# A change to a kernel

A Trainium2 kernel in raw Bass for eight cores. Each change is traced through the code before it is run; then its result is given, and at the end why.

## The inputs

From the reference program:

~~~python
D_MODEL = 1024
BATCH = 8
SEQ = 2048
DEPTH = 1
MLA_HEADS = D_MODEL // 128
QK_NOPE_DIM = 64
QK_ROPE_DIM = 32
V_HEAD_DIM = 64
Q_LORA_RANK = 3 * D_MODEL // 8
KV_LORA_RANK = D_MODEL // 4
MLA_WIDTH = MLA_HEADS * V_HEAD_DIM
CONV_CHANNELS = D_MODEL - MLA_WIDTH
CONV_WIDTH = 31
ROPE_THETA = 10000.0
Q_BLOCK = 128
N_EXPERTS = 16
CAPACITY_FACTOR = 2
D_FF_EXPERT = 2 * D_MODEL
IN_COLS = Q_LORA_RANK + KV_LORA_RANK + QK_ROPE_DIM + 2 * CONV_CHANNELS
DEEPNORM_ALPHA = (2.0 * DEPTH) ** 0.25
DEEPNORM_BETA = (8.0 * DEPTH) ** -0.25
LN_EPS = 1e-5
RMS_EPS = 1e-6
def setup_inputs(seed: int = 0) -> dict:
    key = jax.random.key(seed)
    ks = jax.random.split(key, 24)
    f32 = jnp.float32
    L = DEPTH
    def nrm(k, shape, scale):
        return jax.random.normal(k, shape, f32) * scale
    def gain(k, shape):
        return 1.0 + 0.02 * jax.random.normal(k, shape, f32)
    x = jax.random.normal(ks[0], (BATCH, SEQ, D_MODEL), f32)
    offsets = jax.random.randint(ks[1], (BATCH, 1), 0, 64, dtype=jnp.int32)
    positions = jnp.arange(SEQ, dtype=jnp.int32)[None, :] + offsets
    return {
        "x": x,
        "positions": positions,
        "emb_ln_g": gain(ks[2], (D_MODEL,)),
        "emb_ln_b": nrm(ks[3], (D_MODEL,), 0.02),
        "w_in": nrm(ks[4], (L, D_MODEL, IN_COLS), D_MODEL ** -0.5),
        "q_norm_g": gain(ks[5], (L, Q_LORA_RANK)),
        "w_qb": nrm(ks[6], (L, Q_LORA_RANK, MLA_HEADS * (QK_NOPE_DIM + QK_ROPE_DIM)), Q_LORA_RANK ** -0.5),
        "kv_norm_g": gain(ks[7], (L, KV_LORA_RANK)),
        "w_kvb": nrm(ks[8], (L, KV_LORA_RANK, MLA_HEADS * (QK_NOPE_DIM + V_HEAD_DIM)), KV_LORA_RANK ** -0.5),
        "conv_w": nrm(ks[9], (L, CONV_WIDTH, CONV_CHANNELS), CONV_WIDTH ** -0.5),
        "conv_b": nrm(ks[10], (L, CONV_CHANNELS), 0.02),
        "conv_ln_g": gain(ks[11], (L, CONV_CHANNELS)),
        "conv_ln_b": nrm(ks[12], (L, CONV_CHANNELS), 0.02),
        "w_o": nrm(ks[13], (L, MLA_WIDTH + CONV_CHANNELS, D_MODEL), D_MODEL ** -0.5 * DEEPNORM_BETA),
        "ln1_g": gain(ks[14], (L, D_MODEL)),
        "ln1_b": nrm(ks[15], (L, D_MODEL), 0.02),
        "w_router": nrm(ks[16], (L, D_MODEL, N_EXPERTS), D_MODEL ** -0.5),
        "w_gate": nrm(ks[17], (L, N_EXPERTS, D_MODEL, D_FF_EXPERT), D_MODEL ** -0.5),
        "w_up": nrm(ks[18], (L, N_EXPERTS, D_MODEL, D_FF_EXPERT), D_MODEL ** -0.5),
        "w_down": nrm(ks[19], (L, N_EXPERTS, D_FF_EXPERT, D_MODEL), D_FF_EXPERT ** -0.5 * DEEPNORM_BETA),
        "ln2_g": gain(ks[20], (L, D_MODEL)),
        "ln2_b": nrm(ks[21], (L, D_MODEL), 0.02),
    }
~~~

## The kernel

This version passes the check below. Parts that the changes do not touch are left out, as marked.

~~~python
import contextlib
import numpy as np
import ml_dtypes
import concourse.bass as bass
import concourse.mybir as mybir
from concourse.bass_utils import run_bass_kernel_spmd
F32 = mybir.dt.float32
BF16 = mybir.dt.bfloat16
I32 = mybir.dt.int32
AF = mybir.ActivationFunctionType
ALU = mybir.AluOpType
AX = mybir.AxisListType
S = 2048
D = 1024
NT = 16
H = 8
# ... lines 17 to 31 left out
class Arena:
# ... lines 33 to 40 left out
    def alloc(self, name, shape, dtype):
        esz = 2 if dtype == BF16 else 4
        nbytes = esz
        for d_ in shape[1:]:
            nbytes *= d_
        nbytes = (nbytes + 63) // 64 * 64
        for i, (lo, hi) in enumerate(self.free):
            if hi - lo >= nbytes:
                self.free[i] = (lo + nbytes, hi)
                self.n += 1
                t = self.nc.alloc_sbuf_tensor_at("%s_%d" % (name, self.n), list(shape), dtype, offset=lo)
                self.live[id(t)] = (lo, lo + nbytes)
                return t
        raise RuntimeError("SBUF arena out of memory for %s (%d bytes) free=%s" % (name, nbytes, self.free))
    def release(self, *tiles):
        for t in tiles:
            self.pending.append(self.live.pop(id(t)))
# ... lines 58 to 69 left out
def build():
    nc = bass.Bass("TRN2", target_bir_lowering=False)
    ar = Arena(nc)
    st = contextlib.ExitStack()
    def sem(name):
        return st.enter_context(nc.semaphore(name))
    def din(name, shape, dtype=F32):
        return nc.dram_tensor(name, list(shape), dtype, kind="ExternalInput").ap()
# ... lines 78 to 107 left out
    out_d = nc.dram_tensor("out", [S, D], F32, kind="ExternalOutput").ap()
    macc = nc.dram_tensor("moe_acc", [S, D], F32).ap()
    wgu_s = nc.dram_tensor("w_gu_bf16", [len(PRE), 128, 16 * FG], BF16).ap()
    wd_s = nc.dram_tensor("w_down_bf16", [len(PRE), 128, FPC * D], BF16).ap()
    pst = [nc.alloc_psum_tensor("ps%d" % i, [128, 1024], F32) for i in range(4)]
    def bank(i):
        return pst[i // 2][:, (i % 2) * 512:(i % 2 + 1) * 512]
    def bankb(i):
        return pst[i // 2].bitcast(BF16)[:, (i % 2) * 1024:(i % 2 + 1) * 1024]
# ... lines 117 to 119 left out
    def ln_tiles(nm, nrot):
        return [dict(st=ar.alloc(nm + "st", [128, 2, 6], F32), mv=ar.alloc(nm + "mv", [128, 2], F32), sd=ar.alloc(nm + "sd", [128, 1], F32),
                     rs=ar.alloc(nm + "rs", [128, 1], F32), nm=ar.alloc(nm + "nm", [128, 1], F32)) for _ in range(nrot)]
    def ln_free(lst):
        for d_ in lst:
            ar.release(d_["st"], d_["mv"], d_["sd"], d_["rs"], d_["nm"])
    identf = ar.alloc("identf", [128, 128], F32)
    identb = ar.alloc("identb", [128, 128], BF16)
    onesf = ar.alloc("onesf", [128, 128], F32)
# ... lines 129 to 132 left out
    gmat = ar.alloc("gmat", [128, 128], F32)
    epsln = ar.alloc("epsln", [128, 1], F32)
    epsrms = ar.alloc("epsrms", [128, 1], F32)
    wq_f = ar.alloc("wq_f", [128, 3, 768], F32)
# ... lines 137 to 147 stand in the diff
    rt1 = ar.alloc("rt1", [128, 512], F32)
    rti = ar.alloc("rti", [128, 512], I32)
    rsc = [ar.alloc("rsc", [128, 512], F32) for _ in range(2)]
    invf = ar.alloc("invf", [128, 1], F32)
    cw = ar.alloc("cw", [128, 4 * 31], F32)
    Dg = ar.alloc("Dg", [128, 4 * 31, 128], BF16)
    hT = ar.alloc("hT", [128, 8, S], BF16)
    g0a = ar.alloc("g0", [128, D], F32)
    b0a = ar.alloc("b0", [128, D], F32)
    NR1 = 6
    xta = [ar.alloc("xt", [128, D], F32) for _ in range(NR1)]
# ... lines 159 to 165 stand in the diff
    def cast_chunks(e, lo, hi):
        for i in range(lo, hi):
            e.dma_start(out=wgu_s[i], in_=wgu_d[PRE[i]]).then_inc(precast, 16)
            e.dma_start(out=wd_s[i], in_=wd_d[PRE[i]]).then_inc(precast, 16)
# ... lines 170 to 176 left out
    def row_loads(passes, p):
        return 16 * sum(len(range(p, NT, ring)) for ring in passes if p < ring)
    ld_xa = ld_row
    st_rope = sem("st_rope")
    pool_c = sem("pool_const")
    dve_wp = sem("dve_wprep")
# ... lines 183 to 187 left out
    dve_hb = sem("dve_hb")
    act_sin = sem("act_sin")
# ... lines 190 to 192 left out
    act_hT = sem("act_hT")
    pool_g = sem("pool_gain")
    pe_tr = sem("pe_hbT")
    def sp_s0(e):
# ... lines 197 to 200 left out
        e.dma_start(out=wq_f[:], in_=wqb_d.rearrange("(k p) f -> p k f", p=128)).then_inc(ld_w, 16)
# ... lines 202 to 206 left out
        e.dma_start(out=cw[:], in_=cw_d).then_inc(ld_cw, 16)
        e.dma_start(out=g0a[:], in_=g0_d).then_inc(ld_g0, 16)
        e.dma_start(out=b0a[:], in_=b0_d).then_inc(ld_g0, 16)
        for t in range(NR1):
# ... lines 211 to 224 stand in the diff
        e.memset(onesf[:], 1.0).then_inc(pool_c, 1)
        e.memset(onesb[:], 1.0).then_inc(pool_c, 1)
        e.memset(epsln[:], LN_EPS).then_inc(pool_c, 1)
        e.memset(epsrms[:], RMS_EPS).then_inc(pool_c, 1)
        e.wait_ge(ld_g0, 32)
        for t in range(NT):
            xt = xta[t % NR1]
            e.wait_ge(act_xn, t + 1)
            e.tensor_tensor(out=xt[:], in0=xt[:], in1=g0a[:], op=ALU.mult).then_inc(pool_g, 1)
    def dve_s0(e):
        e.wait_ge(ld_w, 64)
# ... lines 236 to 245 stand in the diff
            e.tensor_scalar(out=Wk2[:, k, :, :], in0=src[:, :, 0:64], scalar1=sc, scalar2=None, op0=ALU.mult).then_inc(dve_wp, 1)
            e.tensor_scalar(out=Wv[:, k, :, :], in0=src[:, :, 64:128], scalar1=sc, scalar2=None, op0=ALU.mult).then_inc(dve_wp, 1)
        e.wait_ge(ld_pos, 32)
        e.tensor_copy(out=ang[:], in_=pos_i[:]).then_inc(dve_rr, 1)
        e.wait_ge(dve_rr, 1)
        e.tensor_scalar(out=ang[:], in0=ang[:], scalar1=invf[:], scalar2=None, op0=ALU.mult).then_inc(dve_rr, 1)
        for i, shift in enumerate((0.0, PI / 2.0)):
            n = 2 + 10 * i
            e.wait_ge(dve_rr, n)
            e.tensor_scalar(out=rt0[:], in0=ang[:], scalar1=shift, scalar2=1.0 / TWO_PI, op0=ALU.add, op1=ALU.mult).then_inc(dve_rr, 1)
# ... lines 256 to 259 left out
            if i > 0:
                e.wait_ge(act_sin, i)
            e.tensor_scalar(out=rt1[:], in0=ang[:], scalar1=shift, scalar2=None, op0=ALU.add).then_inc(dve_rr, 1)
            e.wait_ge(dve_rr, n + 4)
            e.scalar_tensor_tensor(out=rt1[:], in0=rt0[:], scalar=-TWO_PI, in1=rt1[:], op0=ALU.mult, op1=ALU.add).then_inc(dve_rr, 1)
# ... lines 265 to 267 left out
            e.scalar_tensor_tensor(out=rt1[:], in0=rt0[:], scalar=-TWO_PI, in1=rt1[:], op0=ALU.mult, op1=ALU.add).then_inc(dve_rr, 1)
# ... lines 269 to 271 left out
            e.scalar_tensor_tensor(out=rt1[:], in0=rt0[:], scalar=TWO_PI, in1=rt1[:], op0=ALU.mult, op1=ALU.add).then_inc(dve_rr, 1)
# ... lines 273 to 276 left out
        for m in range(4):
            e.tensor_tensor(out=Dg[:, m * 31:(m + 1) * 31, :], in0=identb[:].unsqueeze(1).to_broadcast([128, 31, 128]),
                            in1=cw[:, m * 31:(m + 1) * 31].unsqueeze(2).to_broadcast([128, 31, 128]), op=ALU.mult).then_inc(dve_dg, 1)
        e.wait_ge(ld_g0, 32)
        for it in range(NT + 2):
# ... lines 282 to 296 left out
            if 0 <= t < NT:
                p = t % NR1
                e.wait_ge(pool_g, t + 1)
                if t >= NR1:
                    e.wait_ge(pe_tr, t - NR1 + 1)
                e.tensor_tensor(out=hb[p][:], in0=xta[p][:], in1=b0a[:], op=ALU.add).then_inc(dve_hb, 1)
    def act_s0(e):
        e.wait_ge(pool_c, 4)
        for i in range(2):
            e.wait_ge(dve_rr, 12 + 10 * i)
            e.activation(out=rsc[i][:], in_=rt1[:], func=AF.Sin).then_inc(act_sin, 1)
        for it in range(NT + 3):
            t = it
            if t < NT:
                T = lnA[t % NR1]
                e.wait_ge(dve_ag, t + 1)
                e.activation(out=T["sd"][:], in_=T["mv"][:, 1:2], func=AF.Ln, bias=epsln[:], scale=1.0).then_inc(act_ln, 1)
                e.wait_ge(act_ln, t + 1)
                e.activation(out=T["rs"][:], in_=T["sd"][:], func=AF.Exp, scale=-0.5).then_inc(act_rs, 1)
            t = it - 1
            if 0 <= t < NT:
# ... lines 318 to 320 left out
                e.activation(out=xta[p][:], in_=xta[p][:], func=AF.Identity, bias=T["nm"][:], scale=T["rs"][:]).then_inc(act_xn, 1)
            t = it - 3
            if 0 <= t < NT:
                e.wait_ge(pe_tr, t + 1)
                e.activation(out=hT[:, :, t * 128:(t + 1) * 128], in_=bankb(t % 2).rearrange("p (k c) -> p k c", c=128), func=AF.Copy).then_inc(act_hT, 1)
    def pe_s0(e):
        e.wait_ge(ld_const, 64)
        for t in range(NT):
            e.wait_ge(dve_hb, t + 1)
            if t >= 2:
                e.wait_ge(act_hT, t - 1)
# ... lines 332 to 338 stand in the diff
    convT = ar.alloc("convT", [128, 4, S], BF16)
    hcp = ar.alloc("hcp", [128, 4, S + 30], BF16)
    cb = ar.alloc("cb", [128, 4], F32)
    clg = ar.alloc("clg", [128, 4], F32)
    clb = ar.alloc("clb", [128, 4], F32)
    sig = [ar.alloc("sig", [128, 512], F32) for _ in range(2)]
    yc = [ar.alloc("yc", [128, 4, 512], F32) for _ in range(2)]
    ysq = [ar.alloc("ysq", [128, 512], F32) for _ in range(2)]
    cmean = [ar.alloc("cmean", [128, 512], F32) for _ in range(2)]
    cm2 = [ar.alloc("cm2", [128, 512], F32) for _ in range(2)]
    crstd = [ar.alloc("crstd", [128, 512], F32) for _ in range(2)]
    ctmp = [ar.alloc("ctmp", [128, 512], F32) for _ in range(2)]
# ... lines 351 to 364 left out
    def sp_s1(e):
        gate(e, end_s0)
# ... lines 367 to 369 left out
    def pool_s1(e):
# ... lines 371 to 373 left out
        e.memset(hcp[:, :, S + 15:S + 30], 0.0).then_inc(pool_edge, 1)
# ... lines 375 to 379 left out
    def pe_s1(e):
        gate(e, end_s0)
        e.wait_ge(ld_wc, 16)
        for it in range(16):
# ... lines 384 to 394 left out
        for i in range(17):
# ... lines 396 to 403 left out
            if i >= 1:
# ... lines 405 to 411 left out
                e.matmul(bank(s1 + 1), lhsT=onesf[:], rhs=ysq[j % 2][:], start=(m == 0), stop=(m == 3)).then_inc(pe_stat, 1)
    def act_s1(e):
        gate(e, end_s0)
        for it in range(16):
# ... lines 416 to 420 left out
        for i in range(19):
            if i < 16:
# ... lines 423 to 429 left out
                e.activation(out=ysq[i % 2][:], in_=bank(i % 2), func=AF.Square, bias=cb[:, m:m + 1], scale=1.0).then_inc(act_ysq, 1)
            if i >= 6 and (i - 6) % 4 == 0:
                b = (i - 6) // 4
                e.wait_ge(dve_nb, 3 * b + 3)
                e.activation(out=crstd[b % 2][:], in_=cm2[b % 2][:], func=AF.Ln, bias=epsln[:], scale=1.0).then_inc(act_cln, 1)
                e.wait_ge(act_cln, b + 1)
                e.activation(out=crstd[b % 2][:], in_=crstd[b % 2][:], func=AF.Exp, scale=-0.5).then_inc(act_crs, 1)
                for m in range(4):
                    n = 4 * b + m
                    e.wait_ge(pool_cm, n + 1)
                    e.activation(out=convT[:, m, b * 512:(b + 1) * 512], in_=ctmp[m % 2][:], func=AF.Silu, bias=clb[:, m:m + 1], scale=clg[:, m:m + 1]).then_inc(act_silu, 1)
    def dve_s1(e):
        gate(e, end_s0)
        for it in range(16):
# ... lines 444 to 446 left out
        for b in range(4):
            s1 = 4 + (b % 2) * 2
            pb = b % 2
            e.wait_ge(pe_stat, 4 * b + 4)
            e.tensor_scalar(out=cmean[pb][:], in0=bank(s1), scalar1=1.0 / 512.0, scalar2=None, op0=ALU.mult).then_inc(dve_nb, 1)
            e.wait_ge(dve_nb, 3 * b + 1)
            e.tensor_tensor(out=cm2[pb][:], in0=cmean[pb][:], in1=cmean[pb][:], op=ALU.mult).then_inc(dve_nb, 1)
            e.wait_ge(dve_nb, 3 * b + 2)
            e.scalar_tensor_tensor(out=cm2[pb][:], in0=bank(s1 + 1), scalar=1.0 / 512.0, in1=cm2[pb][:], op0=ALU.mult, op1=ALU.subtract).then_inc(dve_nb, 1)
            for m in range(4):
# ... lines 457 to 459 left out
                e.tensor_tensor(out=ctmp[m % 2][:], in0=yc[pb][:, m, :], in1=cmean[pb][:], op=ALU.subtract).then_inc(dve_sub, 1)
    end_s1 = [(act_silu, 16), (pe_stat, 16), (dve_sub, 16), (pool_cm, 16)]
    ar.release(wc, hcp, cw, cb, clg, clb, Dg, *sig, *yc, *ysq, *cmean, *cm2, *crstd, *ctmp)
    ar.flush()
# ... lines 464 to 657 stand in the diff
    rec = [ar.alloc("rec", [128, 4], F32) for _ in range(2)]
    wo = ar.alloc("wo", [128, 8, D], BF16)
    ld_wo = sem("ld_wo")
# ... lines 661 to 666 left out
    def pe_s3(e):
        gate(e, end_s2)
        for i in range(NST + 1):
            if i < NST:
                h, qb, kp = i // 32, (i // 8) % 4, i % 8
                if i >= 2:
# ... lines 673 to 679 stand in the diff
                h, g, kp = j // 32, j // 8, j % 8
                O = bank(4 + g % 2).rearrange("p (q c) -> p q c", c=128)
                e.wait_ge(act_p, j + 1)
                if kp == 0 and g >= 2:
                    e.wait_ge(dve_o, g - 1)
                for half in range(2):
                    kt = kp * 2 + half
                    for qt in range(4):
                        i_ = e.matmul(O[:, qt, 0:65], lhsT=ptb[j % 3][:, half * 512 + qt * 128:half * 512 + (qt + 1) * 128], rhs=vaug[:, kt, h, :],
                                      start=(kt == 0 and qt == 0), stop=(kt == 15), skip_group_check=True)
                i_.then_inc(pe_pv, 1)
    def pool_s3(e):
        gate(e, end_s2)
        e.dma_start(out=wo[:], in_=wo_d.rearrange("(k p) f -> p k f", p=128)).then_inc(ld_wo, 16)
        cast_chunks(e, 11, len(PRE))
    def act_s3(e):
        gate(e, end_s2)
        for i in range(NST):
# ... lines 698 to 700 left out
            e.activation(out=ptb[i % 3][:], in_=pst[i % 2][:], func=AF.Exp, scale=SCALE).then_inc(act_p, 1)
    def dve_s3(e):
        gate(e, end_s2)
        for g in range(32):
            h, qb = divmod(g, 4)
# ... lines 706 to 709 left out
            for qt in range(4):
                i_ = e.tensor_scalar(out=attn_tok[:, qb * 4 + qt, h * 64:(h + 1) * 64], in0=O[:, qt, 0:64], scalar1=rec[g % 2][:, qt:qt + 1], scalar2=None, op0=ALU.mult)
# ... lines 712 to 726 left out
    def act_s4(e):
        gate(e, end_s3)
        for t in range(NT):
            e.wait_ge(pe_at, t + 1)
            e.activation(out=attnT[:, :, t * 128:(t + 1) * 128], in_=bankb(t % 2)[:, 0:512].rearrange("p (k c) -> p k c", c=128), func=AF.Copy).then_inc(act_at, 1)
# ... lines 732 to 793 left out
    def sp_s5(e):
        gate(e, end_s4)
        for dst, src in ((g0, g0_d), (b0, b0_d)):
            e.dma_start(out=dst[:], in_=src).then_inc(ld_s5, 16)
        e.dma_start(out=wr[:], in_=wr_d.rearrange("(k p) f -> p k f", p=128)).then_inc(ld_s5, 16)
        for dst, src in ((g1, g1_d), (b1, b1_d), (g1pk, g1pk_d), (b1pk, b1pk_d)):
            e.dma_start(out=dst[:], in_=src).then_inc(ld_s5, 16)
# ... lines 801 to 808 left out
    def pool_s5(e):
        gate(e, end_s4)
        e.wait_ge(dve_p5, 7)
        for it in range(2, NT + 6):
# ... lines 813 to 818 left out
            if 0 <= t < NT:
# ... lines 820 to 825 left out
                e.tensor_tensor(out=r_[:], in0=r_[:], in1=b1[:], op=ALU.add).then_inc(pool_r, 1)
    def pe_s5(e):
# ... lines 828 to 834 left out
        for it in range(2, NT + 7):
            t = it - 2
            if 0 <= t < NT:
                if t >= 2:
                    e.wait_ge(dve_z, 2 * (t - 1))
                for half in range(2):
                    pw = bank(2 * (t % 2) + half)
                    hs = slice(half * 512, (half + 1) * 512)
                    for k in range(8):
                        src = attnT[:, k, t * 128:(t + 1) * 128] if k < 4 else convT[:, k - 4, t * 128:(t + 1) * 128]
# ... lines 845 to 856 left out
            if 0 <= t < NT:
# ... lines 858 to 863 left out
                e.matmul(lgb[p], lhsT=onesf[0:1, :], rhs=brow[:], start=False, stop=True).then_inc(pe_lg, 1)
    def act_s5(e):
        gate(e, end_s4)
        for it in range(NT + 8):
            t = it
            if t < NT:
                T = lnB[t % NRL]
                e.wait_ge(dve_bag, t + 1)
                e.activation(out=T["sd"][:], in_=T["mv"][:, 1:2], func=AF.Ln, bias=epsln[:], scale=1.0).then_inc(act_bln, 1)
                e.wait_ge(act_bln, t + 1)
                e.activation(out=T["rs"][:], in_=T["sd"][:], func=AF.Exp, scale=-0.5).then_inc(act_brs, 1)
            t = it - 4
            if 0 <= t < NT:
                T = lnC[t % NRL]
                e.wait_ge(dve_cag, t + 1)
                e.activation(out=T["sd"][:], in_=T["mv"][:, 1:2], func=AF.Ln, bias=epsln[:], scale=1.0).then_inc(act_cl, 1)
                e.wait_ge(act_cl, t + 1)
                e.activation(out=T["rs"][:], in_=T["sd"][:], func=AF.Exp, scale=-0.5).then_inc(act_crs5, 1)
            t = it - 1
            if 0 <= t < NT:
# ... lines 884 to 886 left out
                e.activation(out=xt[:], in_=xt[:], func=AF.Identity, bias=T["nm"][:], scale=T["rs"][:]).then_inc(act_bxn, 1)
            t = it - 5
            if 0 <= t < NT:
# ... lines 890 to 892 left out
                e.activation(out=z[:], in_=z[:], func=AF.Identity, bias=T["nm"][:], scale=T["rs"][:]).then_inc(act_zn, 1)
            t = it - 6
            if 0 <= t < NT:
                e.wait_ge(act_zn, t + 1)
                e.activation(out=h1b[:, t, :], in_=zt[t % NRZ][:], func=AF.Copy).then_inc(act_h1b, 1)
# ... lines 898 to 900 left out
                e.activation(out=h1T[t % 2][:], in_=pst[2][:], func=AF.Copy).then_inc(act_h1T, 1)
            t = it - 7
            if 0 <= t < NT:
# ... lines 904 to 907 left out
                e.activation(out=sex[p][:], in_=lgb[p], func=AF.Exp, bias=nmx[p][:], scale=1.0).then_inc(act_se, 1)
    def dve_s5(e):
# ... lines 910 to 925 left out
        for it in range(NT + 8):
# ... lines 927 to 936 left out
            if 0 <= t < NT:
# ... lines 938 to 944 left out
                for half in range(2):
                    hs = slice(half * 512, (half + 1) * 512)
                    e.wait_ge(pe_wo, 2 * t + half + 1)
                    e.tensor_tensor(out=z[:, hs], in0=xt[:, hs], in1=bank(2 * (t % 2) + half), op=ALU.add).then_inc(dve_z, 1)
# ... lines 949 to 968 left out
            if 0 <= t < NT:
# ... lines 970 to 975 left out
                e.tensor_reduce(out=ssum[p][:], in_=sex[p][:], axis=AX.X, op=ALU.add).then_inc(dve_sm, 1)
# ... lines 977 to 1028 left out
    def dve_s6(e):
# ... lines 1030 to 1036 left out
        for i in range(1, NBIS + 1):
# ... lines 1038 to 1040 left out
            e.tensor_scalar(out=junk[:], in0=A8[:], scalar1=cand[:], scalar2=None, op0=ALU.is_ge, op1=ALU.add, accum_out=cnt[:]).then_inc(dve_tk, 1)
# ... lines 1042 to 1046 left out
            e.tensor_tensor(out=thr[:], in0=thr[:], in1=dlt[:], op=ALU.add).then_inc(dve_tk, 1)
            e.wait_ge(dve_tk, n + 4)
            e.tensor_scalar(out=cand[:], in0=thr[:], scalar1=step * 0.5, scalar2=None, op0=ALU.add).then_inc(dve_tk, 1)
# ... lines 1050 to 1061 left out
        e.tensor_copy(out=ahl[:].rearrange("p (t e) c -> p t e c", e=E)[:, :, :, 2:4], in_=tp[:].unsqueeze(2).to_broadcast([128, NT, E, 2])).then_inc(dve_tk, 1)
# ... lines 1063 to 1296 left out
        for it in range(NT + 1):
# ... lines 1298 to 1313 left out
        for it in range(NT + 2):
# ... lines 1315 to 1385 left out
def _consts():
# ... lines 1387 to 1390 left out
    half = 16
# ... lines 1392 to 1439 left out
    cores = list(range(8))
# ... lines 1441 to 1444 left out
~~~

## The check

Each version is built for the chip and then run in the instruction-level simulator with its race detector on. The run must end, and the outputs must be finite and agree with the reference within bounds. A version can fail by a data race, a semaphore race, a deadlock, NaN or inf, wrong values, a read of memory that it has not written, or a refusal by the build. The simulator fills memory that was never written with NaN and refuses most reads of bytes that still belong to an earlier tile.

## Change 1, to the kernel above

~~~diff
--- before.py
+++ after.py
@@ -137,11 +137,12 @@
     wkv_f = ar.alloc("wkv_f", [128, 2, 1024], F32)
     qg = ar.alloc("qg", [128, 3], F32)
     kvg = ar.alloc("kvg", [128, 2], F32)
-    Wq2 = ar.alloc("Wq2", [128, 3, 8, 128], BF16)
+    Wqn = ar.alloc("Wqn", [128, 3, 8, 64], BF16)
+    Wqr = ar.alloc("Wqr", [128, 3, 2, 2, 2, 2, 32], BF16)
     Wk2 = ar.alloc("Wk2", [128, 2, 8, 64], BF16)
     Wv = ar.alloc("Wv", [128, 2, 8, 64], BF16)
-    cosT = ar.alloc("cosT", [96, S], F32)
-    sinT = ar.alloc("sinT", [96, S], F32)
+    cosT = ar.alloc("cosT", [128, S], F32)
+    sinT = ar.alloc("sinT", [128, S], F32)
     pos_i = ar.alloc("pos_i", [128, 512], I32)
     ang = ar.alloc("ang", [128, 512], F32)
     rt0 = ar.alloc("rt0", [128, 512], F32)
@@ -159,7 +160,7 @@
     hb = [ar.alloc("hb", [128, D], BF16) for _ in range(NR1)]
     lnA = ln_tiles("lnA", NR1)
     wc = ar.alloc("wc", [128, 8, 1024], BF16)
-    wl = ar.alloc("wl", [128, 8, 704], BF16)
+    wl = ar.alloc("wl", [128, 8, 672], BF16)
     ld_wc = sem("ld_wc")
     ld_wl = sem("ld_wl")
     precast = sem("precast")
@@ -211,14 +212,15 @@
             e.dma_start(out=xta[t][:], in_=x_d[t * 128:(t + 1) * 128, :]).then_inc(ld_xa[t], 16)
         e.dma_start(out=tp[:].rearrange("p t c -> p (t c)"), in_=c_tp_d).then_inc(ld_tk, 16)
         e.dma_start(out=gmat[:], in_=c_gmat_d).then_inc(ld_tk, 16)
-        for i, dst in enumerate((sinT, cosT)):
-            e.wait_ge(act_sin, i + 1)
-            for blk in range(4):
-                e.dma_start(out=dst[64:96, blk * 512:(blk + 1) * 512], in_=rsc[i][blk * 32:(blk + 1) * 32, :]).then_inc(st_rope, 16)
         for t in range(NR1, NT):
             p = t % NR1
             e.wait_ge(dve_hb, t - NR1 + 1)
             e.dma_start(out=xta[p][:], in_=x_d[t * 128:(t + 1) * 128, :]).then_inc(ld_xa[p], 16)
+        for i, dst in enumerate((sinT, cosT)):
+            e.wait_ge(act_sin, i + 1)
+            for blk in range(4):
+                for q in range(4):
+                    e.dma_start(out=dst[q * 32:(q + 1) * 32, blk * 512:(blk + 1) * 512], in_=rsc[i][blk * 32:(blk + 1) * 32, :]).then_inc(st_rope, 16)
     def pool_s0(e):
         e.dma_start(out=wc[:], in_=w_in_d.rearrange("(k p) f -> p k f", p=128)[:, :, 672:1696]).then_inc(ld_wc, 16)
         e.dma_start(out=wl[:, :, 0:672], in_=w_in_d.rearrange("(k p) f -> p k f", p=128)[:, :, 0:672]).then_inc(ld_wl, 16)
@@ -236,10 +238,15 @@
         for k in range(3):
             src = wq_f[:, k, :].rearrange("p (h c) -> p h c", c=96)
             sc = qg[:, k:k + 1]
-            e.tensor_scalar(out=Wq2[:, k, :, 64:96], in0=src[:, :, 64:96], scalar1=sc, scalar2=None, op0=ALU.mult).then_inc(dve_wp, 1)
-            e.tensor_scalar(out=Wq2[:, k, :, 0:64], in0=src[:, :, 0:64], scalar1=sc, scalar2=None, op0=ALU.mult).then_inc(dve_wp, 1)
-            e.tensor_scalar(out=Wq2[:, k, :, 96:112], in0=src[:, :, 80:96], scalar1=sc, scalar2=-1.0, op0=ALU.mult, op1=ALU.mult).then_inc(dve_wp, 1)
-            e.tensor_scalar(out=Wq2[:, k, :, 112:128], in0=src[:, :, 64:80], scalar1=sc, scalar2=None, op0=ALU.mult).then_inc(dve_wp, 1)
+            e.tensor_scalar(out=Wqn[:, k, :, :], in0=src[:, :, 0:64], scalar1=sc, scalar2=None, op0=ALU.mult).then_inc(dve_wp, 1)
+            rsrc = wq_f[:, k, :].rearrange("p (g a r c) -> p g a r c", g=2, a=2, r=2)
+            for odd in range(2):
+                rs_ = rsrc[:, :, :, odd, :]
+                dx = Wqr[:, k, 0, :, 1 - odd, :, :]
+                dr = Wqr[:, k, 1, :, 1 - odd, :, :]
+                e.tensor_scalar(out=dx, in0=rs_[:, :, :, 64:96], scalar1=sc, scalar2=None, op0=ALU.mult).then_inc(dve_wp, 1)
+                e.tensor_scalar(out=dr[:, :, :, 0:16], in0=rs_[:, :, :, 80:96], scalar1=sc, scalar2=-1.0, op0=ALU.mult, op1=ALU.mult).then_inc(dve_wp, 1)
+                e.tensor_scalar(out=dr[:, :, :, 16:32], in0=rs_[:, :, :, 64:80], scalar1=sc, scalar2=None, op0=ALU.mult).then_inc(dve_wp, 1)
         for k in range(2):
             src = wkv_f[:, k, :].rearrange("p (h c) -> p h c", c=128)
             sc = kvg[:, k:k + 1]
@@ -332,7 +339,7 @@
             for k in range(8):
                 i_ = e.transpose(out=bankb(t % 2)[:, k * 128:(k + 1) * 128], in_=hb[t % NR1][:, k * 128:(k + 1) * 128], identity=identb[:])
             i_.then_inc(pe_tr, 1)
-    end_s0 = [(act_hT, NT), (dve_hb, NT), (pe_tr, NT), (pool_g, NT), (st_rope, 128)]
+    end_s0 = [(act_hT, NT), (dve_hb, NT), (pe_tr, NT), (pool_g, NT), (st_rope, 512)]
     ar.release(wq_f, wkv_f, qg, kvg, pos_i, ang, rt0, rt1, rti, invf, *rsc, *xta, *hb, g0a, b0a)
     ln_free(lnA)
     ar.flush()
@@ -464,194 +471,281 @@
     qT = ar.alloc("qT", [128, 8, S], BF16)
     kT = ar.alloc("kT", [128, 8, S], BF16)
     vaug = ar.alloc("vaug", [128, NT, 8, 65], BF16)
+    wlr = ar.alloc("wlr", [128, 8, 2, 128], BF16)
     cqb = ar.alloc("cqb", [128, 3, 512], BF16)
     ckvb = ar.alloc("ckvb", [128, 2, 512], BF16)
     cqn = [ar.alloc("cqn", [128, 3, 512], BF16) for _ in range(2)]
     ckvn = [ar.alloc("ckvn", [128, 2, 512], BF16) for _ in range(2)]
-    sqq = [ar.alloc("sqq", [128, 512], F32) for _ in range(2)]
+    sqq = [ar.alloc("sqq", [128, 512], F32) for _ in range(3)]
+    sqa = ar.alloc("sqa", [128, 512], F32)
     rq = ar.alloc("rq", [128, 512], F32)
     rk = ar.alloc("rk", [128, 512], F32)
-    t1 = ar.alloc("t1", [96, 512], F32)
-    t2 = ar.alloc("t2", [96, 512], F32)
+    t1 = ar.alloc("t1", [128, 512], F32)
+    t2 = ar.alloc("t2", [128, 512], F32)
+    kR = ar.alloc("kR", [128, 512], BF16)
     pool_v1 = sem("pool_vones")
+    pool_qz = sem("pool_qzero")
     dve_wl = sem("dve_wl")
     pe_pj = sem("pe_latent")
     pe_ss = sem("pe_sumsq")
-    pe_kr = sem("pe_krope")
+    pe_rp = sem("pe_rope")
     act_sq = sem("act_sumsq")
     act_rl = sem("act_rms_ln")
     act_rq = sem("act_rq")
     act_rk = sem("act_rk")
+    dve_ps = sem("dve_presum")
     dve_cn = sem("dve_latent")
-    dve_rope = sem("dve_rope")
-    dve_kc = sem("dve_kcopy")
-    act_kc = sem("act_kcopy")
+    dve_rm = sem("dve_ropemul")
+    dve_ra = sem("dve_ropeadd")
+    dve_k = sem("dve_kcopy")
     pe_q = sem("pe_q")
     pe_k = sem("pe_k")
     pe_v = sem("pe_v")
     act_q = sem("act_q")
     act_k = sem("act_k")
     act_v = sem("act_v")
-    phases = [("P", 0), ("P", 1), ("H", 0), ("P", 2), ("H", 1), ("P", 3), ("H", 2), ("H", 3)]
-    rope_at = {}
-    n_ = 0
-    for kind, b in phases:
-        for h in (range(1) if kind == "P" else range(H)):
-            for j in range(3):
-                n_ += 1
-                rope_at[(kind, b, h, j)] = n_
+    vbank = (3, 6, 3, 7)
+    def rope_event(b, kind):
+        return 3 * b if kind == 2 else 3 * b + 1 + kind
+    def rope_adds(r):
+        return sum(3 if j % 3 == 0 else 4 for j in range(r))
     def pool_s2(e):
         gate(e, end_s1)
+        for h0, q in ((0, 3), (2, 2), (1, 1), (3, 0)):
+            e.memset(qT[q * 32:(q + 1) * 32, h0::4, :], 0.0).then_inc(pool_qz, 1)
         cast_chunks(e, 5, 11)
+        e.wait_ge(pool_qz, 4)
         e.memset(vaug[:, :, :, 64:65], 1.0).then_inc(pool_v1, 1)
     def pe_s2(e):
         gate(e, end_s1)
-        e.wait_ge(dve_wl, 2)
-        for kind, b in phases:
-            if kind == "P":
-                for c in range(6):
-                    if c < 5:
-                        n = 5 * b + c
-                        col0 = 128 * c
-                        if n >= 2:
-                            e.wait_ge(act_sq, n - 1)
-                        for k in range(8):
-                            i_ = e.matmul(bank(n % 2), lhsT=wl[:, k, col0:col0 + 128], rhs=hT[:, k, b * 512:(b + 1) * 512], start=(k == 0), stop=(k == 7))
-                        i_.then_inc(pe_pj, 1)
-                    else:
-                        if b == 1:
-                            e.wait_ge(dve_rope, rope_at[("P", 0, 0, 2)])
-                        elif b >= 2:
-                            e.wait_ge(act_v, 4 * (b - 1))
-                        for k in range(8):
-                            e.matmul(bank(4)[64:96, :], lhsT=wl[:, k, 640:672], rhs=hT[:, k, b * 512:(b + 1) * 512], start=(k == 0), stop=(k == 7))
-                        for k in range(8):
-                            i_ = e.matmul(bank(5)[64:96, :], lhsT=wl[:, k, 672:704], rhs=hT[:, k, b * 512:(b + 1) * 512], start=(k == 0), stop=(k == 7))
-                        i_.then_inc(pe_kr, 1)
-                    if c >= 1:
-                        j = c - 1
-                        n = 5 * b + j
-                        e.wait_ge(act_sq, n + 1)
-                        if j < 3:
-                            if j == 0 and b >= 1:
-                                e.wait_ge(act_rq, b)
-                            e.matmul(bank(2), lhsT=onesf[:], rhs=sqq[n % 2][:], start=(j == 0), stop=(j == 2)).then_inc(pe_ss, 1)
-                        else:
-                            if j == 3 and b >= 1:
-                                e.wait_ge(act_rk, b)
-                            e.matmul(bank(3), lhsT=onesf[:], rhs=sqq[n % 2][:], start=(j == 3), stop=(j == 4)).then_inc(pe_ss, 1)
+        e.wait_ge(dve_wl, 3)
+        def latent(b, c):
+            n = 5 * b + c
+            if n >= 2:
+                e.wait_ge(act_sq, n - 1)
+            for k in range(8):
+                i_ = e.matmul(bank(n % 2), lhsT=wl[:, k, 128 * c:128 * (c + 1)], rhs=hT[:, k, b * 512:(b + 1) * 512], start=(k == 0), stop=(k == 7))
+            i_.then_inc(pe_pj, 1)
+        def sumsq_q(b):
+            e.wait_ge(dve_ps, 3 * b + 2)
+            if b >= 1:
+                e.wait_ge(act_rl, 2 * b)
+            e.matmul(bank(2), lhsT=onesf[:], rhs=sqa[:], start=True, stop=True).then_inc(pe_ss, 1)
+        def sumsq_k(b):
+            e.wait_ge(dve_ps, 3 * b + 3)
+            e.wait_ge(act_rl, 2 * b + 1)
+            e.matmul(bank(2), lhsT=onesf[:], rhs=sqa[:], start=True, stop=True).then_inc(pe_ss, 1)
+        def rope_k(b):
+            r = rope_event(b, 2)
+            if r >= 1:
+                e.wait_ge(dve_rm, 2 * r)
+            for v in range(2):
+                for k in range(8):
+                    i_ = e.matmul(bank(4 + v), lhsT=wlr[:, k, v, :], rhs=hT[:, k, b * 512:(b + 1) * 512], start=(k == 0), stop=(k == 7))
+            i_.then_inc(pe_rp, 1)
+        def rope_q(b, g):
+            if g == 0:
+                e.wait_ge(dve_cn, 5 * b + 3)
+            e.wait_ge(dve_rm, 2 * rope_event(b, g))
+            for v in range(2):
+                for k in range(3):
+                    i_ = e.matmul(bank(4 + v), lhsT=Wqr[:, k, v, g, :, :, :].rearrange("p o a c -> p (o a c)"), rhs=cqn[b % 2][:, k, :], start=(k == 0), stop=(k == 2))
+            i_.then_inc(pe_rp, 1)
+        def pair_q(b, p):
+            if p >= 2:
+                e.wait_ge(act_q, 8 * b + 2 * (p - 1))
+            elif b >= 1:
+                e.wait_ge(act_v, 4 * (b - 1) + 2 + 2 * p)
+            for k in range(3):
+                i_ = e.matmul(bank(6 + p % 2), lhsT=Wqn[:, k, 2 * p:2 * p + 2, :].rearrange("p h c -> p (h c)"), rhs=cqn[b % 2][:, k, :], start=(k == 0), stop=(k == 2))
+            i_.then_inc(pe_q, 1)
+        def pair_k(b, p):
+            if p == 0:
+                e.wait_ge(dve_cn, 5 * b + 5)
+            if p < 2:
+                e.wait_ge(act_q, 8 * b + 6 + 2 * p)
             else:
-                e.wait_ge(dve_cn, 5 * b + 5)
-                for h in range(H):
-                    pq = 6 + (h % 2)
-                    pr = 4 + (h % 2)
-                    if h >= 2:
-                        e.wait_ge(act_q, 8 * b + h - 1)
-                        e.wait_ge(dve_rope, rope_at[("H", b, h - 2, 2)])
-                    else:
-                        if b >= 1:
-                            e.wait_ge(act_k, 8 * b)
-                        if b < 3:
-                            e.wait_ge(dve_rope, rope_at[("P", b + 1, 0, 2)])
-                        else:
-                            e.wait_ge(act_v, 4 * b)
-                    for k in range(3):
-                        e.matmul(bank(pq)[0:96, :], lhsT=Wq2[:, k, h, 0:96], rhs=cqn[b % 2][:, k, :], start=(k == 0), stop=(k == 2))
-                    for k in range(3):
-                        i_ = e.matmul(bank(pr)[64:96, :], lhsT=Wq2[:, k, h, 96:128], rhs=cqn[b % 2][:, k, :], start=(k == 0), stop=(k == 2))
-                    i_.then_inc(pe_q, 1)
-                for h in range(H):
-                    pk = 6 + (h % 2)
-                    if h >= 2:
-                        e.wait_ge(act_k, 8 * b + h - 1)
-                    else:
-                        e.wait_ge(act_q, 8 * b + 7 + h)
-                        e.wait_ge(dve_rope, rope_at[("H", b, 6 + h, 2)])
-                    for k in range(2):
-                        i_ = e.matmul(bank(pk)[0:64, :], lhsT=Wk2[:, k, h, :], rhs=ckvn[b % 2][:, k, :], start=(k == 0), stop=(k == 1))
-                    i_.then_inc(pe_k, 1)
+                e.wait_ge(act_k, 4 * b + p - 1)
+                e.wait_ge(dve_k, 4 * b + p - 1)
+            for k in range(2):
+                i_ = e.matmul(bank(6 + p % 2), lhsT=Wk2[:, k, 2 * p:2 * p + 2, :].rearrange("p h c -> p (h c)"), rhs=ckvn[b % 2][:, k, :], start=(k == 0), stop=(k == 1))
+            i_.then_inc(pe_k, 1)
+        def value(b, tt):
+            if tt == 0 and b >= 1:
+                e.wait_ge(act_v, 4 * b - 1)
+            if tt % 2 == 1:
+                e.wait_ge(act_k, 4 * b + 3 + tt // 2)
+                e.wait_ge(dve_k, 4 * b + 3 + tt // 2)
+            if tt == 2:
+                e.wait_ge(act_v, 4 * b + 1)
+            for k in range(2):
+                i_ = e.matmul(bank(vbank[tt]), lhsT=ckvn[b % 2][:, k, tt * 128:(tt + 1) * 128], rhs=Wv[:, k, :, :].rearrange("p h c -> p (h c)"), start=(k == 0), stop=(k == 1))
+            i_.then_inc(pe_v, 1)
+        for st_ in range(5):
+            b = st_
+            d = st_ - 1
+            if b < 4:
+                latent(b, 0)
+                latent(b, 1)
+            if d >= 0:
+                rope_q(d, 0)
+            if b < 4:
+                latent(b, 2)
+            if d >= 0:
+                pair_q(d, 0)
+                pair_q(d, 1)
+            if b < 4:
+                latent(b, 3)
+                sumsq_q(b)
+            if d >= 0:
+                rope_q(d, 1)
+            if b < 4:
+                latent(b, 4)
+            if d >= 0:
+                pair_q(d, 2)
+                pair_q(d, 3)
+            if b < 4:
+                rope_k(b)
+                sumsq_k(b)
+            if d >= 0:
+                for p in range(4):
+                    pair_k(d, p)
                 for tt in range(4):
-                    if tt >= 2:
-                        e.wait_ge(act_v, 4 * b + tt - 1)
-                    for k in range(2):
-                        i_ = e.matmul(bank(4 + (tt % 2)), lhsT=ckvn[b % 2][:, k, tt * 128:(tt + 1) * 128], rhs=Wv[:, k, :, :].rearrange("p h c -> p (h c)"), start=(k == 0), stop=(k == 1))
-                    i_.then_inc(pe_v, 1)
+                    value(d, tt)
     def act_s2(e):
         gate(e, end_s1)
-        for kind, b in phases:
+        def latent(b, c):
+            n = 5 * b + c
+            e.wait_ge(pe_pj, n + 1)
+            if c == 0 and b >= 1:
+                e.wait_ge(dve_cn, 5 * b - 2)
+            if c == 3 and b >= 1:
+                e.wait_ge(dve_cn, 5 * b)
+            e.activation(out=(cqb[:, c, :] if c < 3 else ckvb[:, c - 3, :]), in_=bank(n % 2), func=AF.Copy)
+            if c >= 3:
+                e.wait_ge(dve_ps, 3 * b + 1)
+            elif b >= 1:
+                e.wait_ge(dve_ps, 3 * b)
+            e.activation(out=sqq[c % 3][:], in_=bank(n % 2), func=AF.Square).then_inc(act_sq, 1)
+        def rms_q(b):
+            e.wait_ge(pe_ss, 2 * b + 1)
+            e.activation(out=rq[:], in_=bank(2), func=AF.Ln, bias=epsrms[:], scale=1.0 / 384.0).then_inc(act_rl, 1)
+            e.wait_ge(act_rl, 2 * b + 1)
+            e.activation(out=rq[:], in_=rq[:], func=AF.Exp, scale=-0.5).then_inc(act_rq, 1)
+        def rms_k(b):
+            e.wait_ge(pe_ss, 2 * b + 2)
+            e.activation(out=rk[:], in_=bank(2), func=AF.Ln, bias=epsrms[:], scale=1.0 / 256.0).then_inc(act_rl, 1)
+            e.wait_ge(act_rl, 2 * b + 2)
+            e.activation(out=rk[:], in_=rk[:], func=AF.Exp, scale=-0.5).then_inc(act_rk, 1)
+        def pair_q(b, p):
             bs = slice(b * 512, (b + 1) * 512)
-            if kind == "P":
-                for c in range(5):
-                    n = 5 * b + c
-                    e.wait_ge(pe_pj, n + 1)
-                    if c == 0 and b >= 1:
-                        e.wait_ge(dve_cn, 5 * b)
-                    dst = cqb[:, c, :] if c < 3 else ckvb[:, c - 3, :]
-                    e.activation(out=dst, in_=bank(n % 2), func=AF.Copy)
-                    if n >= 2:
-                        e.wait_ge(pe_ss, n - 1)
-                    e.activation(out=sqq[n % 2][:], in_=bank(n % 2), func=AF.Square).then_inc(act_sq, 1)
-                e.wait_ge(pe_ss, 5 * b + 3)
-                e.activation(out=rq[:], in_=bank(2), func=AF.Ln, bias=epsrms[:], scale=1.0 / 384.0).then_inc(act_rl, 1)
-                e.wait_ge(act_rl, 2 * b + 1)
-                e.activation(out=rq[:], in_=rq[:], func=AF.Exp, scale=-0.5).then_inc(act_rq, 1)
-                e.wait_ge(pe_ss, 5 * b + 5)
-                e.activation(out=rk[:], in_=bank(3), func=AF.Ln, bias=epsrms[:], scale=1.0 / 256.0).then_inc(act_rl, 1)
-                e.wait_ge(act_rl, 2 * b + 2)
-                e.activation(out=rk[:], in_=rk[:], func=AF.Exp, scale=-0.5).then_inc(act_rk, 1)
-                e.wait_ge(dve_rope, rope_at[("P", b, 0, 2)])
-                for h in range(2, H, 2):
-                    e.activation(out=kT[64:96, h, bs], in_=kT[64:96, 0, bs], func=AF.Copy).then_inc(act_kc, 1)
-            else:
-                for h in range(H):
-                    e.wait_ge(pe_q, 8 * b + h + 1)
-                    e.activation(out=qT[0:64, h, bs], in_=bank(6 + h % 2)[0:64, :], func=AF.Copy).then_inc(act_q, 1)
-                for h in range(H):
-                    e.wait_ge(pe_k, 8 * b + h + 1)
-                    e.activation(out=kT[0:64, h, bs], in_=bank(6 + h % 2)[0:64, :], func=AF.Copy).then_inc(act_k, 1)
+            e.wait_ge(pe_q, 4 * b + p + 1)
+            e.activation(out=qT[0:64, 2 * p, bs], in_=bank(6 + p % 2)[0:64, :], func=AF.Copy).then_inc(act_q, 1)
+            e.activation(out=qT[64:128, 2 * p + 1, bs], in_=bank(6 + p % 2)[64:128, :], func=AF.Copy).then_inc(act_q, 1)
+        for st_ in range(5):
+            b = st_
+            d = st_ - 1
+            if b < 4:
+                latent(b, 0)
+                latent(b, 1)
+                latent(b, 2)
+            if d >= 0:
+                pair_q(d, 0)
+                pair_q(d, 1)
+            if b < 4:
+                latent(b, 3)
+                rms_q(b)
+                latent(b, 4)
+            if d >= 0:
+                pair_q(d, 2)
+                pair_q(d, 3)
+            if b < 4:
+                rms_k(b)
+            if d >= 0:
+                ds = slice(d * 512, (d + 1) * 512)
+                for p in range(4):
+                    e.wait_ge(pe_k, 4 * d + p + 1)
+                    e.activation(out=kT[0:64, 2 * p, ds], in_=bank(6 + p % 2)[0:64, :], func=AF.Copy).then_inc(act_k, 1)
                 for tt in range(4):
-                    t = 4 * b + tt
+                    t = 4 * d + tt
                     e.wait_ge(pe_v, t + 1)
-                    e.activation(out=vaug[:, t, :, 0:64], in_=bank(4 + tt % 2).rearrange("p (h c) -> p h c", c=64), func=AF.Copy).then_inc(act_v, 1)
+                    e.activation(out=vaug[:, t, :, 0:64], in_=bank(vbank[tt]).rearrange("p (h c) -> p h c", c=64), func=AF.Copy).then_inc(act_v, 1)
     def dve_s2(e):
         gate(e, end_s1)
         e.wait_ge(ld_wl, 16)
-        e.tensor_scalar(out=wl[:, :, 672:688], in0=wl[:, :, 656:672], scalar1=-1.0, scalar2=None, op0=ALU.mult).then_inc(dve_wl, 1)
-        e.tensor_copy(out=wl[:, :, 688:704], in_=wl[:, :, 640:656]).then_inc(dve_wl, 1)
-        for kind, b in phases:
-            pb = b % 2
+        e.tensor_copy(out=wlr[:, :, 0, :].rearrange("p k (q c) -> p k q c", c=32), in_=wl[:, :, 640:672].unsqueeze(2).to_broadcast([128, 8, 4, 32])).then_inc(dve_wl, 1)
+        e.tensor_scalar(out=wlr[:, :, 1, :].rearrange("p k (q c) -> p k q c", c=32)[:, :, :, 0:16], in0=wl[:, :, 656:672].unsqueeze(2).to_broadcast([128, 8, 4, 16]), scalar1=-1.0, scalar2=None, op0=ALU.mult).then_inc(dve_wl, 1)
+        e.tensor_copy(out=wlr[:, :, 1, :].rearrange("p k (q c) -> p k q c", c=32)[:, :, :, 16:32], in_=wl[:, :, 640:656].unsqueeze(2).to_broadcast([128, 8, 4, 16])).then_inc(dve_wl, 1)
+        def rope_mul(b, kind):
+            r = rope_event(b, kind)
             bs = slice(b * 512, (b + 1) * 512)
-            if kind == "P":
-                e.wait_ge(act_rq, b + 1)
-                if b >= 2:
-                    e.wait_ge(pe_v, 4 * (b - 1))
-                for j in range(3):
-                    e.tensor_tensor(out=cqn[pb][:, j, :], in0=cqb[:, j, :], in1=rq[:], op=ALU.mult).then_inc(dve_cn, 1)
-                e.wait_ge(act_rk, b + 1)
-                for j in range(2):
-                    e.tensor_tensor(out=ckvn[pb][:, j, :], in0=ckvb[:, j, :], in1=rk[:], op=ALU.mult).then_inc(dve_cn, 1)
-                n = rope_at[("P", b, 0, 0)]
-                e.wait_ge(pe_kr, b + 1)
-                if n > 1:
-                    e.wait_ge(dve_rope, n - 1)
-                e.tensor_tensor(out=t1[64:96, :], in0=bank(4)[64:96, :], in1=cosT[64:96, bs], op=ALU.mult).then_inc(dve_rope, 1)
-                e.tensor_tensor(out=t2[64:96, :], in0=bank(5)[64:96, :], in1=sinT[64:96, bs], op=ALU.mult).then_inc(dve_rope, 1)
-                e.wait_ge(dve_rope, n + 1)
-                e.tensor_tensor(out=kT[64:96, 0, bs], in0=t1[64:96, :], in1=t2[64:96, :], op=ALU.add).then_inc(dve_rope, 1)
-                e.wait_ge(dve_rope, n + 2)
-                for h in range(1, H, 2):
-                    e.tensor_copy(out=kT[64:96, h, bs], in_=kT[64:96, 0, bs]).then_inc(dve_kc, 1)
-            else:
-                for h in range(H):
-                    n = rope_at[("H", b, h, 0)]
-                    e.wait_ge(pe_q, 8 * b + h + 1)
-                    e.wait_ge(dve_rope, n - 1)
-                    e.tensor_tensor(out=t1[64:96, :], in0=bank(6 + h % 2)[64:96, :], in1=cosT[64:96, bs], op=ALU.mult).then_inc(dve_rope, 1)
-                    e.tensor_tensor(out=t2[64:96, :], in0=bank(4 + h % 2)[64:96, :], in1=sinT[64:96, bs], op=ALU.mult).then_inc(dve_rope, 1)
-                    e.wait_ge(dve_rope, n + 1)
-                    e.tensor_tensor(out=qT[64:96, h, bs], in0=t1[64:96, :], in1=t2[64:96, :], op=ALU.add).then_inc(dve_rope, 1)
-    end_s2 = [(act_q, 32), (act_k, 32), (act_v, 16), (act_kc, 12), (dve_kc, 16), (dve_rope, n_), (pe_v, 16), (pool_v1, 1)]
-    ar.release(hT, wl, cqb, ckvb, *cqn, *ckvn, *sqq, rq, rk, t1, t2, cosT, sinT, Wq2, Wk2, Wv)
+            e.wait_ge(pe_rp, r + 1)
+            if r >= 1:
+                e.wait_ge(dve_ra, rope_adds(r))
+            e.tensor_tensor(out=t1[:], in0=bank(4), in1=cosT[:, bs], op=ALU.mult).then_inc(dve_rm, 1)
+            e.tensor_tensor(out=t2[:], in0=bank(5), in1=sinT[:, bs], op=ALU.mult).then_inc(dve_rm, 1)
+            e.wait_ge(dve_rm, 2 * r + 2)
+        def rope_q(b, g):
+            rope_mul(b, g)
+            r = rope_event(b, g)
+            for q in range(4):
+                h = 4 * g + (1, 3, 0, 2)[q]
+                qs = slice(q * 32, (q + 1) * 32)
+                e.tensor_tensor(out=qT[qs, h, b * 512:(b + 1) * 512], in0=t1[qs, :], in1=t2[qs, :], op=ALU.add).then_inc(dve_ra, 1)
+        def rope_k(b):
+            rope_mul(b, 2)
+            r = rope_event(b, 2)
+            bs = slice(b * 512, (b + 1) * 512)
+            e.tensor_tensor(out=kR[:], in0=t1[:], in1=t2[:], op=ALU.add).then_inc(dve_ra, 1)
+            e.wait_ge(dve_ra, rope_adds(r) + 1)
+            e.tensor_copy(out=kT[64:128, 0::2, bs], in_=kR[64:128, :].unsqueeze(1).to_broadcast([64, 4, 512])).then_inc(dve_ra, 1)
+            e.tensor_copy(out=kT[0:64, 1::2, bs], in_=kR[0:64, :].unsqueeze(1).to_broadcast([64, 4, 512])).then_inc(dve_ra, 1)
+        def presum_a(b):
+            e.wait_ge(act_sq, 5 * b + 2)
+            if b >= 1:
+                e.wait_ge(pe_ss, 2 * b)
+            e.tensor_tensor(out=sqa[:], in0=sqq[0][:], in1=sqq[1][:], op=ALU.add).then_inc(dve_ps, 1)
+        def presum_b(b):
+            e.wait_ge(act_sq, 5 * b + 3)
+            e.wait_ge(dve_ps, 3 * b + 1)
+            e.tensor_tensor(out=sqa[:], in0=sqa[:], in1=sqq[2][:], op=ALU.add).then_inc(dve_ps, 1)
+        def presum_k(b):
+            e.wait_ge(act_sq, 5 * b + 5)
+            e.wait_ge(pe_ss, 2 * b + 1)
+            e.tensor_tensor(out=sqa[:], in0=sqq[0][:], in1=sqq[1][:], op=ALU.add).then_inc(dve_ps, 1)
+        def norm_q(b):
+            e.wait_ge(act_rq, b + 1)
+            if b >= 2:
+                e.wait_ge(pe_v, 4 * (b - 1))
+            for j in range(3):
+                e.tensor_tensor(out=cqn[b % 2][:, j, :], in0=cqb[:, j, :], in1=rq[:], op=ALU.mult).then_inc(dve_cn, 1)
+        def norm_k(b):
+            e.wait_ge(act_rk, b + 1)
+            for j in range(2):
+                e.tensor_tensor(out=ckvn[b % 2][:, j, :], in0=ckvb[:, j, :], in1=rk[:], op=ALU.mult).then_inc(dve_cn, 1)
+        for st_ in range(5):
+            b = st_
+            d = st_ - 1
+            if b < 4:
+                presum_a(b)
+            if d >= 0:
+                rope_q(d, 0)
+            if b < 4:
+                presum_b(b)
+            if d >= 0:
+                rope_q(d, 1)
+            if b < 4:
+                presum_k(b)
+                norm_q(b)
+            if d >= 0:
+                for p in range(4):
+                    e.wait_ge(pe_k, 4 * d + p + 1)
+                    e.tensor_copy(out=kT[64:128, 2 * p + 1, d * 512:(d + 1) * 512], in_=bank(6 + p % 2)[64:128, :]).then_inc(dve_k, 1)
+            if b < 4:
+                rope_k(b)
+                norm_k(b)
+    end_s2 = [(act_q, 32), (act_k, 16), (act_v, 16), (dve_k, 16), (dve_ra, rope_adds(12)), (pe_v, 16), (pool_v1, 1), (pool_qz, 4)]
+    ar.release(hT, wl, wlr, cqb, ckvb, *cqn, *ckvn, *sqq, sqa, rq, rk, t1, t2, kR, cosT, sinT, Wqn, Wqr, Wk2, Wv)
     ar.flush()
     attn_tok = ar.alloc("attn_tok", [128, NT, 512], BF16)
     ptb = [ar.alloc("ptb", [128, 1024], BF16) for _ in range(3)]
@@ -673,7 +767,7 @@
                     e.wait_ge(act_p, i - 1)
                 for half in range(2):
                     kt = kp * 2 + half
-                    i_ = e.matmul(pst[i % 2][:, half * 512:(half + 1) * 512], lhsT=kT[0:96, h, kt * 128:(kt + 1) * 128], rhs=qT[0:96, h, qb * 512:(qb + 1) * 512], start=True, stop=True)
+                    i_ = e.matmul(pst[i % 2][:, half * 512:(half + 1) * 512], lhsT=kT[:, h, kt * 128:(kt + 1) * 128], rhs=qT[:, h, qb * 512:(qb + 1) * 512], start=True, stop=True)
                 i_.then_inc(pe_s, 1)
             if i >= 1:
                 j = i - 1
~~~

### Trace

1. The hunks, in order.
 - Allocations: `Wq2` becomes `Wqn` and `Wqr`; `cosT` and `sinT` go to 128 partitions; `wl` goes from 704 to 672 columns.
 - `sp_s0`: the rope DMAs move after the row loads and go four ways (`st_rope`).
 - `dve_s0`: new weight packing (`dve_wp`).
 - `end_s0`: `st_rope` 512.
 - Stage 2: rewritten. New are `wlr`, `sqa`, a third `sqq`, `kR`, zeroed parts of `qT`, and semaphores `pool_qz`, `pe_rp`, `dve_ps`, `dve_rm`, `dve_ra`, `dve_k`. Banks are 0/1 latent, 2 sums, 3/6/7 values, 4/5 rope, 6/7 q and k.
 - Stage 3: scores contract over 128 rows.

2. Space. `Wqn` is 3072 bytes and `Wqr` 3*2*2*2*2*32*2 = 3072, together the old 6144. `wl` falls by 512. Stage 2 gains 4096 + 2048 + 2048 + 1024 = 9216. With offsets counted from the end of the constants and the arena taken first-fit, the stage 2 holes are 1152 at 16384, 46656 at 44160, 63360 at 123584, and the tail from 197696. `qT`, `wlr`, `cqb`, `ckvb` and `cqn[0]` leave 1600 of the second hole. `kT`, `vaug`, `cqn[1]`, both `ckvn` and three `sqq` leave 640 of the third. `sqa`, `rq`, `rk`, `t1` and `t2` need 10240 of the tail; `kR` (1024) enters the 1152 hole. With 208 KiB usable and about 2.2 KiB of printed constants the tail is about 13100 bytes. Some constants and the arena's bound are in left-out lines, so the total cannot be closed exactly; about 2.8 KB remains for them.

3. Rope tables. Each of 2 tables issues 4*4 DMAs: 32*16 = 512, the new gate value. `rsc[0]` and `rsc[1]` are separate and never rewritten. Could moving the block stall SP? The row loads wait on `dve_hb`, which comes from row work, not from the tables; `act_sin` likewise needs nothing from SP's later loads. No cycle.

4. Head packing. `rsrc` gives head 4g + 2a + r. For `odd=1` the slot is o=0, so columns 0:32 are head 4g+1 and 32:64 head 4g+3; o=1 holds 4g and 4g+2. `rope_q` uses `(1, 3, 0, 2)[q]`, the same order. Its writes: head 0 at rows 64:96, head 2 at 96:128, head 1 at 0:32, head 3 at 32:64. The memsets `((0, 3), (2, 2), (1, 1), (3, 0))` zero exactly the complementary quadrant, and `h0::4` covers the second group. `pair_q` fills rows 0:64 for even and 64:128 for odd heads. All 128 rows of every `qT` head are thus written once.

5. K side. `kT[0:64]` of even heads comes from ACT and `kT[64:128]` of odd heads from DVE; `kR` fills the other half of each. `wlr` repeats the 32 columns four times, so both rope quadrants of `kT` hold the same rotated key and one meets zeros in `qT`. The dot product is the old one. `sinT` and `cosT` hold the same 32 rows in each quadrant, so signs agree.

6. Rope banks. The event order in both PE and DVE is k(0)=0, q(0,0)=1, q(0,1)=2, k(1)=3, ending with q(3,1)=11. PE waits `dve_rm` at 2r before overwriting banks 4 and 5; DVE waits `pe_rp` at r+1. `t1` is rewritten after `rope_adds(r)`: r=1 gives 3, r=3 gives 11, total 3*4 + 4*8 = 44, the `end_s2` value. The adds wait `dve_rm` 2r+2, and the `kR` copies wait one more `dve_ra`. The order holds.

7. Banks 6, 7, 3. `pair_q` p=2 waits `act_q` 8b+2, which is pair 0 fully copied. `pair_k` p=0 waits 8b+6 (pair 2), p=1 waits 8b+8. `pair_k` p=2 waits both `act_k` and `dve_k` at 4b+1. `value` tt=1 waits both at 4b+3, tt=3 at 4b+4; next block's `pair_q` waits `act_v` 4(b-1)+2 for bank 6 and +4 for bank 7. Bank 3: tt=2 waits 4b+1, and the next tt=0 waits 4b-1, which is tt=2 of the block before. Do ACT and DVE collide reading bank 6 together? ACT reads rows 0:64, DVE 64:128; the Trainium skill's PSUM page measured different quadrants of one bank as clean.

8. Sum of squares. `sqq[c % 3]`: c=3,4 reuse slots 0,1 after `dve_ps` 3b+1, which is `presum_a`. For the next block c<3 waits 3b, which covers `presum_b` and `presum_k`. `sqa`: `presum_b` waits `presum_a`; `presum_k` waits `pe_ss` 2b+1; the next `presum_a` waits 2b. Bank 2: `sumsq_q` waits `act_rl` 2b, `sumsq_k` 2b+1, the Ln reads that free it. Values summed are unchanged.

9. Latents. `cqb` is overwritten after `dve_cn` 5b-2 = 5(b-1)+3, `ckvb` after 5b; these match DVE's order, three then two per block. `rope_q` waits 5b+3, `pair_k` 5b+5. `cqn[b % 2]` and `ckvn` are rewritten at b=2 after `pe_v` 4, past every PE use of block 0. The last latent tile is wl columns 512:640, and rope uses 640:672, within 672.

10. Does the interleave lock? Stage 1: PE `latent(1,2)` needs `act_sq` 6, ACT's first latent of the block. ACT's c=3 needs `dve_ps` 4, which needs `act_sq` 7, before `pair_q` in ACT's queue. `sumsq_q(1)` needs `dve_ps` 5, behind DVE's `rope_q(0,0)`, whose matmuls precede. `rope_k(1)` needs `dve_rm` 6 from `rope_q(0,1)`, issued earlier. `sumsq_k(1)` needs `act_sq` 10 and `act_rl` 3, both reached before ACT's `rms_k`. DVE's k copies follow `norm_q(1)`, which needs only `act_rq` 2. Stages 2 and 3 repeat it with `pe_v` 4 and 8 already reached; stage 4 drops the latent half, and its waits lie behind in every queue.

11. Boundaries. PE starts after `dve_wl` 3, covering all of `wlr`, itself behind `ld_wl`. `wlr` overlays `Dg`; `gate(e, end_s1)` precedes its write. `end_s2` counts: 8*4 = 32 `act_q`, 16 `act_k`, 16 `dve_k`, 4 `pool_qz`. The memset starts at 0, 32, 64 and 96 over 32 partitions, and each DVE add has both inputs in one quadrant, so the VectorE quadrant hazard does not arise.

12. Weighing. No printed wait is short, and no bytes are read unwritten. The riskiest new access is the full 128-row score read of `qT`, closed by `(pool_qz, 4)` together with `(act_q, 32)` and `(dve_ra, rope_adds(12))`. The remaining doubt is the unprinted constants against the arena tail. The forecast is that it passes.

Verdict before the run: it passes the check (chance of passing: 88 in 100).

### Result

The version passed the check. It also gave the right result on a Trainium2 chip.

## Why change 1 passed

A near version failed with a data race:

~~~text
RaceCondition: Serialization hazard (Pool instruction with Q7 core 0 writing SBUF partitions 32-47 then Pool instruction with Q7 core 2 writing SBUF partitions 32-47): the earlier instruction is Pool instruction #57 and engine Pool is only synchronized with Pool instructions through #54 when the current instruction issues; two Q7 cores both reading, or both writing, the same 16 SBUF partitions at the same time can corrupt data and hang the Pool engine (seen on trn2 hardware). Make the Pool engine wait for the earlier instruction's completion before it issues the current one.
Earlier instruction:
[cut]
~~~

From that version to this one:

~~~diff
--- before.py
+++ after.py
@@ -515,4 +515,5 @@
             e.memset(qT[q * 32:(q + 1) * 32, h0::4, :], 0.0).then_inc(pool_qz, 1)
         cast_chunks(e, 5, 11)
+        e.wait_ge(pool_qz, 4)
         e.memset(vaug[:, :, :, 64:65], 1.0).then_inc(pool_v1, 1)
     def pe_s2(e):
~~~

The easiest place to break is the Pool queue in `pool_s2`. The four new memsets of `qT` start at partitions 0, 32, 64 and 96, the last printed pair `(3, 0)` at partition 0. `vaug` starts at partition 0 over all 128 partitions. A Pool instruction counts its Q7 cores from its operand's start partition, so core 0 serves partitions 32-47 in the memset of `qT[32:64]`, while core 2 serves those partitions in the `vaug` memset. Program order does not hold one core back for another; the GPSIMD page of the Trainium skill says that consecutive Pool instructions are no barrier between the cores.

`e.wait_ge(pool_qz, 4)` closes this: all four memsets raise `pool_qz`, so the `vaug` memset issues only after they complete. The near version lacks only that line. Its message names core 0, then core 2, both writing partitions 32-47, with Pool synchronized only through #54 while the earlier instruction is #57. The message does not print the later instruction; the code leaves only the `vaug` memset, the one Pool compute instruction between the added line and the gate of `pool_s3` on `end_s2`, which itself lists `(pool_qz, 4)`. The four memsets need no wait among themselves, because their partition ranges are disjoint. The rule comes from the message. That `qT` and `vaug` are different buffers does not help, because the hazard is over partitions.

The trace in hindsight. The forecast was right, but its decisive risk was never examined. Step 11 lists the memset starts "0, 32, 64 and 96 over 32 partitions" only to dismiss a VectorE hazard, and step 12 names the 128-row `qT` read as riskiest, closed by `end_s2`; the new wait inside `pool_s2` is never quoted. In step 10, "`dve_ps` 5, behind DVE's `rope_q(0,0)`, whose matmuls precede" and "`rope_k(1)` needs `dve_rm` 6 from `rope_q(0,1)`" both hold. Step 2 rested on left-out constants and an assumed arena bound; the build settles that space sufficed.

To carry over. When memsets on partial partition ranges are added to the Pool queue before a Pool instruction with another start partition, map the Q7 cores from each start and look for a completion wait between overlapping partitions, even for different buffers.
